# A change to a kernel

A Trainium2 kernel in raw Bass. Each change is traced through the code before it is run; then its result is given, and at the end why.

## The inputs

From the reference program:

~~~python
D_MODEL = 1024
BATCH = 1
SEQ = 1024
DEPTH = 1
DEC_BATCH = 8
DEC_SEQ = 1
PAST_LEN = 512
PAGE_SIZE = 128
HEAD_DIM = 64
DIL_GROUPS = ((128, 1), (512, 4), (2048, 16))
HEADS_PER_GROUP = 4
N_ATTN_HEADS = HEADS_PER_GROUP * len(DIL_GROUPS)
ATTN_W = N_ATTN_HEADS * HEAD_DIM
ATTN_OUT_W = HEADS_PER_GROUP * HEAD_DIM
STRIDE_STEPS = 128
CHUNK = 128
SG_GROUPS = 4
SG_GROUP_W = 128
SG_W = SG_GROUPS * SG_GROUP_W
D_FF = -(-8 * D_MODEL // (3 * 256)) * 256
IN_W = 3 * ATTN_W + 2 * SG_W + 2 * D_MODEL
EPS = 1e-6
SCALE = HEAD_DIM ** -0.5
NEG = -1e30
kernel_name = 'gated_dilated_attn_gmlp_decoder_step'
_drawn_inputs = setup_inputs
def setup_inputs(seed: int = 0) -> dict:
    key = jax.random.key(seed)
    ks = jax.random.split(key, 24)
    f32 = jnp.float32
    def nrm(k, shape, scale):
        return jax.random.normal(k, shape, f32) * scale
    def gain(k, shape):
        return 1.0 + 0.05 * jax.random.normal(k, shape, f32)
    cache_len = [min(w, PAST_LEN) for (w, _) in DIL_GROUPS]
    return {
        'x_prompt': nrm(ks[0], (BATCH, SEQ, D_MODEL), 1.0),
        'x_sample': nrm(ks[1], (DEC_BATCH, DEC_SEQ, D_MODEL), 1.0),
        'cache_win0': nrm(ks[2], (DEPTH, DEC_BATCH, cache_len[0], 2, HEADS_PER_GROUP, HEAD_DIM), 1.0),
        'cache_win1': nrm(ks[3], (DEPTH, DEC_BATCH, cache_len[1], 2, HEADS_PER_GROUP, HEAD_DIM), 1.0),
        'cache_win2': nrm(ks[4], (DEPTH, DEC_BATCH, cache_len[2], 2, HEADS_PER_GROUP, HEAD_DIM), 1.0),
        'g_mix_pre': gain(ks[5], (DEPTH, D_MODEL)),
        'g_mix_post': gain(ks[6], (DEPTH, D_MODEL)),
        'g_ffn_pre': gain(ks[7], (DEPTH, D_MODEL)),
        'g_ffn_post': gain(ks[8], (DEPTH, D_MODEL)),
        'w_in': nrm(ks[9], (DEPTH, D_MODEL, IN_W), D_MODEL ** -0.5),
        'ln_v_g': gain(ks[10], (DEPTH, SG_W)),
        'ln_v_b': nrm(ks[11], (DEPTH, SG_W), 0.02),
        'w_sg': nrm(ks[12], (DEPTH, SG_GROUPS, CHUNK, CHUNK), 0.5 * CHUNK ** -0.5),
        'b_sg': 1.0 + nrm(ks[13], (DEPTH, SG_GROUPS, CHUNK), 0.1),
        'w_proj_attn': nrm(ks[14], (DEPTH, ATTN_OUT_W, D_MODEL), ATTN_OUT_W ** -0.5),
        'w_proj_sg': nrm(ks[15], (DEPTH, SG_W, D_MODEL), SG_W ** -0.5),
        'w_out': nrm(ks[16], (DEPTH, D_MODEL, D_MODEL), D_MODEL ** -0.5),
        'w_gate': nrm(ks[17], (DEPTH, D_MODEL, D_FF), D_MODEL ** -0.5),
        'w_up': nrm(ks[18], (DEPTH, D_MODEL, D_FF), D_MODEL ** -0.5),
        'w_down': nrm(ks[19], (DEPTH, D_FF, D_MODEL), D_FF ** -0.5),
    }
def setup_inputs(seed=0):
    import zlib
    import numpy as np
    out = dict(_drawn_inputs(seed))
    spreads = {}
    factors = {'ln_v_b': 2.759}
    for name, (base, spread) in spreads.items():
        noise = np.random.default_rng([zlib.crc32(name.encode()), seed]).standard_normal(out[name].shape)
        drawn = base * np.exp(spread * noise) if base else spread * noise
        out[name] = __import__('jax').numpy.asarray(drawn.astype(out[name].dtype))
    for name, factor in factors.items():
        out[name] = (out[name] * factor).astype(out[name].dtype)
    return out
~~~

## The kernel

This version passes the check below. Parts that the changes do not touch are left out, as marked.

~~~python
from contextlib import ExitStack
import concourse.bass as bass
from concourse import mybir
ALU = mybir.AluOpType
ACT = mybir.ActivationFunctionType
F32 = mybir.dt.float32
F32R = mybir.dt.float32r
BF16 = mybir.dt.bfloat16
I32 = mybir.dt.int32
P = 128
D = 1024
KD = D // P
SEQ = 1024
NS = 8
NT = SEQ + NS
TG = NT // 3
HD = 64
SLOTS = 4
GROUPS = 3
AW = 768
SGW = 512
FF = 2816
KF = FF // P
U_COL, V_COL = 3 * AW, 3 * AW + SGW
GA_COL = 3 * AW + 2 * SGW
GB_COL = GA_COL + D
DIL = (1, 4, 16)
CKEYS = (128, 128, 32)
EPS = 1e-6
SCALE = HD ** -0.5
NEG = -1e30
STAGES = [("uv", 8, 8), ("qkv0", 9, 9), ("pb", 4, 8), ("gb0", 4, 4), ("qkv1", 9, 9), ("gb1", 4, 4),
          ("ga", 8, 8), ("pa", 2, 8), ("wo", 24, 0), ("ffn", 62, 80), ("tail", 6, 12)]
U0, M0 = {}, {}
_u = _m = 0
for _name, _nu, _nm in STAGES:
    U0[_name], M0[_name] = _u, _m
    _u += _nu
    _m += _nm
UNITS = _u
FG = 4
ROUNDS = KF // FG
RG = (0, 3 * P, 6 * P)
NG = (3 * P, 3 * P, NT - 6 * P)
UF = U0["ffn"] + 2
HEAD = [(0, 0, UF - 2), (0, 1, UF - 2), (1, 0, UF), (1, 1, UF), (1, 2, UF), (0, 2, UF + 2)]
# ... lines 47 to 52 stand in the diff
def rows_of(t):
    return P if t < 8 else NS
def gate_chunks(n):
    return range(0, KD) if n == 0 else range(5 * n + 3, 5 * n + 8)
def gates_done(n):
    return [c // KD for c in gate_chunks(n) if c % KD == KD - 1]
class Steps:
    def __init__(self, eng, sem):
        self.eng, self.sem, self.n, self.term = eng, sem, 0, 0
    def mark(self, ins):
        ins.then_inc(self.sem, 1)
        self.n += 1
    def link(self, ins):
        ins.then_inc(self.sem, 1)
        self.n += 1
        self.eng.wait_ge(self.sem, self.term + self.n)
    def enter(self, i, per):
        self.start, self.per, self.term = self.n, per, i * per
    def leave(self, rounds):
        assert self.n - self.start == self.per, (self.n - self.start, self.per)
        self.n, self.term = self.start + self.per * rounds, 0
def build(nc, A, O):
    ctx = ExitStack()
    sem = lambda name: ctx.enter_context(nc.semaphore(name))
    base = (nc.sbuf_base + 31) // 32 * 32
    RB = KD * NT * 4
    R = [base + RB * i for i in range(5)]
    W = base + 5 * RB
    R4 = base + 4 * RB
# ... lines 82 to 90 left out
    with ctx:
# ... lines 92 to 111 left out
        y2, _ = at("y2", [P, KD, NT], F32, R[3])
# ... lines 113 to 156 left out
        stat, _o = at("stat", [P, 64], F32, _o)
# ... lines 158 to 170 left out
        grow, _o = at("grow", [P, D], F32, _o)
        tA, _o = at("tA", [P, D], F32, _o)
        tB, _o = at("tB", [P, D], F32, _o)
# ... lines 174 to 180 left out
        tb = [(tA, tB, t1b), (t4a, t4b, t1a), (tA, tB, t1b)]
        tz = [at(f"tz{i}", [P, D], F32, R[1] + 4096 * i)[0] for i in range(3)]
        bank = [nc.alloc_psum_tensor(f"bank{i}", [P, 512], F32) for i in range(3)]
        psA = nc.alloc_psum_tensor("psA", [P, 512], F32)
        psB = nc.alloc_psum_tensor("psB", [P, 512], F32)
        psC = nc.alloc_psum_tensor("psC", [P, 512], F32)
        psT = [nc.alloc_psum_tensor(f"psT{i}", [P, 512], F32) for i in range(2)]
# ... lines 188 to 191 left out
        psZ = [psT, psR]
        psZ = [psZ[t % 2] for t in range(7)] + [bank[0:2], [bank[2], psC]]
# ... lines 194 to 225 left out
        xr_in, row_in = [sem(f"x_again{i}") for i in range(9)], sem("gain_row_landed")
# ... lines 227 to 232 left out
        z_turn, z_sq, z_v, z_sd, z_e, z_out = [sem("z_" + s) for s in ("turned", "squared", "var", "sd", "scaled", "stored")]
        z_s = [sem("z_done_dve"), sem("z_done_pool")]
# ... lines 235 to 237 left out
        tok = [slice(P * t, P * t + rows_of(t)) for t in range(9)]
# ... lines 239 to 241 left out
        def x_rows(t):
            return xn[:, t, :] if t < 8 else xs[0:NS, :]
# ... lines 244 to 247 left out
        def _(sp):
# ... lines 249 to 332 left out
            sp.wait_ge(s_oa, 2)
            sp.wait_ge(s_out, 48)
            sp.dma_start(xs[0:NS, :], x_s).then_inc(xr_in[8], 16)
            sp.dma_start(grow[:], A["g_mix_post"][0:1, :].broadcast_to([P, D])).then_inc(row_in, 16)
            for g in range(3):
                for h in range(2):
                    for q in range(4):
                        u = U0["wo"] + 8 * g + 4 * h + q
                        load_w(u, u % 2, chunks(A["w_out"][0], 256 * q, 2, 512 * h, 512), 2)
            wg, wu, wd = A["w_gate"][0], A["w_up"][0], A["w_down"][0]
            def load_pair(u, i, j):
                load_w(u, 0, chunks(wg, 0, 8, 512 * i + P * j, P), 8)
                load_w(u + 1, 1, chunks(wu, 0, 8, 512 * i + P * j, P), 8)
            def load_down(i):
                for j in range(4):
                    load_w(UF + 12 * i + 8 + j, j % 2,
                           wd[bass.ds(512 * i, 512), 256 * j:256 * j + 256].rearrange("(k p) c -> p k c", p=P), 4)
            for j, u in ((0, UF - 2), (1, UF), (0, UF + 2), (2, UF + 4), (3, UF + 6)):
                load_pair(u, 0, j)
            sp.wait_ge(x1_s, 9)
            sp.dma_start(grow[:], A["g_ffn_post"][0:1, :].broadcast_to([P, D])).then_inc(row_in, 16)
            load_down(0)
            with sp.Fori(1, ROUNDS) as i:
                for j in range(FG):
                    load_pair(UF + 12 * i + 2 * j, i, j)
                load_down(i)
            u = U0["tail"]
            for j in range(2):
                load_pair(u + 2 * j, ROUNDS, j)
# ... lines 362 to 372 stand in the diff
            sp.wait_ge(s_out, 48)
            sp.wait_ge(sgv_out, 16)
        @block.tensor
        def _(pe):
            mm = nc.tensor.matmul
            def turn(out, in_):
                k = in_.shape[0]
                return nc.tensor.transpose(out, in_, ident[0:k, 0:k])
            def product3(out, par, ws, hi, lo, k, tg, first, last):
                mm(out[:, 0:TG], w_hi[par][:, ws], hi[:, k, tgc[tg]], start=first, stop=False)
                mm(out[:, 0:TG], w_hi[par][:, ws], lo[:, k, tgc[tg]], start=False, stop=False)
                return mm(out[:, 0:TG], w_lo[par][:, ws], hi[:, k, tgc[tg]], start=False, stop=last)
            def job(m, par, b, tg, kc, width, hi, lo, out=None, wait=True, aside=None):
                if wait:
                    pe.wait_ge(free[tg], m + 1)
                for k in range(kc):
                    if aside and k in aside:
                        aside[k]()
                    ws = slice(width * k + P * b, width * k + P * b + P)
                    ins = product3(out or bank[tg], par, ws, hi, lo, k, tg, k == 0, k == kc - 1)
                return ins.then_inc(full[tg], 1)
            def unit(u, m, par, kc, hi, lo, before=None, after=None, aside=None):
                pe.wait_ge(w_lo_s, u + 1)
                mb_ = 8 // kc
                for b in range(mb_):
                    for tg in range(3):
                        if before and b == 0:
                            before(tg)
                        job(m + b, par, b, tg, kc, P * mb_, hi, lo, aside=aside(tg) if aside else None)
# ... lines 402 to 412 left out
            for step in (0, 1, 2, 3, "a", 4, "b", 5, 6, "c", 7, 8, "d", "e", "f"):
                if isinstance(step, str):
                    first_job("abcdef".index(step))
# ... lines 416 to 490 left out
            def attention(pair, U, M):
# ... lines 492 to 526 left out
                def pv(T, e):
# ... lines 528 to 536 left out
                    for kind, values in enumerate((near, far)):
                        for a, v in enumerate(values):
                            ins = mm(psS[e][0][:, 256 + HD * kind:256 + HD * kind + HD], prT[:, e, b, :], v,
# ... lines 540 to 600 left out
            def merge_step(pair, j, tg):
                if (j, tg) == (0, 1):
                    merge_near(pair)
                elif (j, tg) == (1, 0):
                    merge_place(pair)
                elif (j, tg) == (2, 1):
# ... lines 607 to 614 left out
            def sample_step(j, tg):
# ... lines 616 to 625 left out
                elif j == 5 and tg == 0:
# ... lines 627 to 634 left out
                elif j == 5 and tg == 1:
# ... lines 636 to 643 left out
                elif j == 6 and tg == 0:
# ... lines 645 to 684 left out
            def f_turn(g, k):
# ... lines 686 to 689 left out
                for i in range(3):
                    rows = rows_of(3 * g + i)
                    ins = turn(psT[k % 2][:, P * i:P * i + rows], tb[g][i][0:rows, P * k:P * k + P])
                ins.then_inc(f_t, 1)
            def wo_tile(g, h, q, i, par):
                t = 3 * g + i
                out = psY[h][i][0:rows_of(t), :]
# ... lines 697 to 702 left out
            for g in range(3):
                for n in range(8):
# ... lines 705 to 709 left out
                    for i in range(3):
                        if q == 0 and g:
                            pe.wait_ge(y_free[h], 3 * g - 2 + i)
                        elif q == 0 and h == 0:
# ... lines 714 to 717 left out
                        elif i == 2:
                            ins.then_inc(wo_unit, 1)
                        if g and (n, i) in F_TURNS:
                            f_turn(g - 1, F_TURNS.index((n, i)))
# ... lines 722 to 747 left out
                    pe.wait_ge(y_free[0], 7 + s)
                else:
                    wait_head(s - 3)
                f_job(bank[s % 3], u % 2, tg, ASIDE.get(s, {}))
            def gate_up(i, js):
                for j in js:
                    for e in range(2):
                        pe.wait_ge(w_lo_s, UF + 12 * i + 2 * j + e + 1)
                        for tg in range(3):
                            if isinstance(i, int) and i == 0 and (j, e) == (2, 0):
                                wait_head(9 + tg)
                            pe.wait_ge(free[tg], M0["ffn"] + 16 * i + 2 * j + e + 1)
                            f_job(bank[tg], e, tg)
            def down(i):
                for j in range(4):
                    pe.wait_ge(w_lo_s, UF + 12 * i + 8 + j + 1)
                    for b in range(2):
                        for tg in range(3):
                            if j == 0 and b == 0:
                                pe.wait_ge(ff_l, 12 * i + 9 + tg + 1)
                            pe.wait_ge(free[tg], M0["ffn"] + 16 * i + 8 + 2 * j + b + 1)
                            d_job(bank[tg], w_hi[j % 2], w_lo[j % 2], tg, 4,
                                  lambda k, b=b: slice(256 * k + P * b, 256 * k + P * b + P))
            gate_up(0, (2, 3))
            down(0)
            with pe.Fori(1, ROUNDS) as i:
                gate_up(i, range(FG))
                down(i)
            gate_up(ROUNDS, (0,))
# ... lines 777 to 783 stand in the diff
                ins.then_inc(z_turn, 1)
            for n, (kind, tg, b) in enumerate(TAIL):
                m = M0["tail"] + TAIL_AT[kind] + b
                if (kind, tg, b) == ("d", 1, 0):
                    z_turn_tile(0)
# ... lines 789 to 799 stand in the diff
                    k0, tg0, b0 = TAIL[n - 3]
                    pe.wait_ge(free[tg0], M0["tail"] + TAIL_AT[k0] + b0 + 2)
                if kind == "d":
                    pe.wait_ge(w_lo_s, U0["tail"] + 5 + b // 4)
                    if b == 0:
                        pe.wait_ge(ff_l, 12 * ROUNDS + 3 + tg + 1)
                    d_job(bank[n % 3], d_hi[b // 4], d_lo[b // 4], tg, 2,
                          lambda k, b=b: slice(512 * k + P * (b % 4), 512 * k + P * (b % 4) + P))
                else:
# ... lines 809 to 815 stand in the diff
        @block.scalar
        def _(act):
            fn = nc.scalar.activation
            act.dma_start(g_pre[:], A["g_mix_pre"][0:1, :].broadcast_to([P, D])).then_inc(gpre_in, 16)
            def split(u, par, m_used):
                act.wait_ge(w_in_s[par], 16 * (u // 2 + 1) if isinstance(u, int) else u)
                if m_used is not None:
                    act.wait_ge(full[2], m_used)
                fn(w_hi[par][:], w_raw[par][:], ACT.Copy).then_inc(w_hi_s, 1)
            def split_in(u0, per, i, j, m_used):
                u = u0 + j + 2
                par = u % 2
                if isinstance(i, int):
                    u += per * i
                    if u < UNITS:
                        split(u, par, m_used)
                    return
                act.wait_ge(w_in_s[par], 16 * (u // 2 + 1) + 8 * per * i)
                act.wait_ge(full[2], m_used)
                fn(w_hi[par][:], w_raw[par][:], ACT.Copy).then_inc(w_hi_s, 1)
            def square(t):
                src, rows = (xin[t], P) if t < 8 else (xins, NS)
                act.wait_ge(x_in[t], 16)
                if t >= 6:
                    act.wait_ge(x_sq, t - 5)
                fn(uv[0:rows, 2 + t % 6, 0:D], src[0:rows, :], ACT.Square, accum_out=stat[0:rows, t:t + 1]).then_inc(x_sq, 1)
            def x_high(t):
                n = P if t < 8 else NS
                act.wait_ge(x_t, t + 1)
                for a in range(2):
                    fn(h_hi[:, 4 * a:4 * a + 4, P * t:P * t + n], by4(psX[t % 2][a][:, :], n), ACT.Copy).then_inc(x_hi, 1)
# ... lines 847 to 850 left out
            def rms(t):
                rows = P if t < 8 else NS
                act.wait_ge(x_v, t + 1)
                fn(stat[0:rows, 18 + t:19 + t], stat[0:rows, 9 + t:10 + t], ACT.Sqrt).then_inc(x_sd, 1)
# ... lines 855 to 884 left out
            def qkv_copy(pair, j, tg):
# ... lines 886 to 891 left out
                elif j < 6:
# ... lines 893 to 901 left out
            def kv_copy(pair):
                for a in range(0, 10, 2):
                    act.wait_ge(kv_t, 10 * pair + a + 1)
                    out = vtok[:, 4 * a:4 * a + 4] if a < 6 else kst[:, 4 * (a - 6):4 * (a - 6) + 4]
                    fn(out, by4(psK[a % 4][:, :]), ACT.Copy).then_inc(kv_c[0], 1)
# ... lines 907 to 916 left out
            for j in range(9):
# ... lines 918 to 921 left out
                fn(stat[0:rows, 40:41], stat[0:rows, 39:40], ACT.Sqrt).then_inc(ln_sd, 1)
# ... lines 923 to 939 left out
            def attention(pair, U, M):
                def probs(T, e):
# ... lines 942 to 944 left out
                    for kind, cols in enumerate((slice(256 - n0, 256), slice(256, 256 + 2 * w))):
                        ins = fn(pr[:, e, cols], pr[:, e, cols], ACT.Exp, scale=SCALE, bias=st_at[:, kind, T, e:e + 1],
                                 accum_out=st_at[:, kind, T, 2 + e:3 + e])
                    ins.then_inc(at_p, 1)
                def copy0(T, e):
# ... lines 950 to 954 left out
                    fn(prT[:, e, 0:half, :], by4(psT[0][:, :])[:, 0:half], ACT.Copy).then_inc(at_c0, 1)
# ... lines 956 to 985 left out
            def merge_back(pair):
                for hh in range(2):
                    act.wait_ge(mg_o, 2 * pair + hh + 1)
                    fn(oaT[:, pair, 512 * hh:512 * hh + 512].rearrange("p (i r) -> p r i", r=4), by4(psR[hh][:, :]), ACT.Copy
                       ).then_inc(mg_done, 1)
            def merge_in(pair, j, tg):
                if (j, tg) == (0, 1):
                    merge_copy(pair)
                elif (j, tg) == (1, 1):
                    merge_exp(pair)
                elif (j, tg) == (2, 1):
# ... lines 997 to 1022 left out
            for j in range(8):
                for tg in range(3):
                    act.wait_ge(full[tg], M0["ga"] + j + 1)
                    fn(ga[:, j, tgc[tg]], bank[tg][:, 0:TG], ACT.Tanh, scale=0.5).then_inc(free[tg], 1)
                    if j == 5 and tg == 1:
                        act.wait_ge(s_ssr, 1)
                        fn(ssr[:, 0:312], ssr[:, 0:312], ACT.Exp, scale=SCALE, bias=stat[0:32, 53:54],
                           accum_out=stat[0:32, 54:55]).then_inc(s_exp, 1)
# ... lines 1031 to 1053 left out
            def y_first(g, i):
                t, rows, T = 3 * g + i, rows_of(3 * g + i), tb[g][i]
# ... lines 1056 to 1058 left out
                fn(T[0:rows, 512:D], bank[i][0:rows, :], ACT.Square, accum_out=stat[0:rows, i:i + 1])
                fn(T[0:rows, 0:512], bank[i][0:rows, :], ACT.Copy).then_inc(y_free[0], 1)
            def y_second(g):
                for i in range(3):
                    t, rows, T = 3 * g + i, rows_of(3 * g + i), tb[g][i]
                    act.wait_ge(y_full[1], t + 1)
                    act.wait_ge(y_free[0], t + 1)
                    fn(T[0:rows, 512:D], psY[1][i][0:rows, :], ACT.Square, accum_out=stat[0:rows, 3 + i:4 + i]).then_inc(y_sq, 1)
            def y_root(g):
                act.wait_ge(y_v, g + 1)
                fn(stat[:, 9:12], stat[:, 6:9], ACT.Sqrt, scale=1.0 / D, bias=stat[:, 62:63]).then_inc(y_sd, 1)
            def x1_square(g, i):
                t, rows = 3 * g + i, rows_of(3 * g + i)
                act.wait_ge(x1_s, t + 1)
                fn(tb[g][i][0:rows, :], x_rows(t), ACT.Square, accum_out=stat[0:rows, 15 + i:16 + i]).then_inc(x1_q, 1)
                act.wait_ge(x1_q, t + 1)
                fn(stat[0:rows, 18 + i:19 + i], stat[0:rows, 15 + i:16 + i], ACT.Sqrt, scale=1.0 / D, bias=stat[0:rows, 62:63]
                   ).then_inc(x1_sd, 1)
            def f_scale(g, i):
                t, rows = 3 * g + i, rows_of(3 * g + i)
                act.wait_ge(x1_r, t + 1)
                fn(tb[g][i][0:rows, :], x_rows(t), ACT.Copy, scale=stat[0:rows, 21 + i:22 + i]).then_inc(f_tok, 1)
# ... lines 1081 to 1164 left out
                u = UF + 12 * i + j + 2
                act.wait_ge(w_in_s[j % 2], 16 * ((UF + j + 2) // 2 + 1) + 96 * i)
                act.wait_ge(full[2], m + 1)
                fn(w_hi[j % 2][:], w_raw[j % 2][:], ACT.Copy).then_inc(w_hi_s, 1)
            def ffn_round(i, first):
                for j in range(first, FG):
                    m = M0["ffn"] + 16 * i + 2 * j
                    for tg in range(3):
                        silu(m, tg, bank[tg], 12 * i + 3 * j + tg - 2)
                    split_ff(i, 2 * j, m)
                    for tg in range(3):
                        a_high(m + 1, j, tg)
                    split_ff(i, 2 * j + 1, m + 1)
                for j in range(4):
                    split_ff(i, 8 + j, M0["ffn"] + 16 * i + 8 + 2 * j + 1)
            ffn_round(0, 2)
            with act.Fori(1, ROUNDS) as i:
                ffn_round(i, 0)
            M, G = M0["tail"], 12 * ROUNDS
            for tg in range(3):
                silu(M, tg, bank[tg], G + tg - 2)
            split_ff(ROUNDS, 0, M)
            for tg in range(3):
                a_high(M + 1, 0, tg)
            split_ff(ROUNDS, 1, M + 1)
            def split_down(j):
                act.wait_ge(w_in_s[j], 16 * ((U0["tail"] + 4) // 2 + 1))
                fn(d_hi[j][:], w_raw[j][:], ACT.Copy).then_inc(w_hi_s, 1)
            def at_bank(job):
# ... lines 1194 to 1221 stand in the diff
        def _(dve):
            v = nc.vector
            st = Steps(dve, dve_s)
            for tg in range(3):
                dve.sem_inc(free[tg], 1)
            dve.sem_inc(at_gu, 2)
            v.memset(stat[:, 62:63], EPS)
            def lo_split(u, par):
                dve.wait_ge(w_hi_s, u + 1)
                v.tensor_tensor(w_lo[par][:], w_raw[par][:], w_hi[par][:].bitcast(F32), ALU.subtract).then_inc(w_lo_s, 1)
            def lo_in(u0, per, i, j):
                par = (u0 + j) % 2
                u = u0 + j + 2 + per * i
                if not isinstance(u, int) or u < UNITS:
                    lo_split(u, par)
            def x_low(t):
                n = P if t < 8 else NS
                for a in range(2):
                    dve.wait_ge(x_hi, 2 * t + a + 1)
                    hi = h_hi[:, 4 * a:4 * a + 4, P * t:P * t + n].bitcast(F32)
                    ins = v.tensor_tensor(h_lo[:, 4 * a:4 * a + 4, P * t:P * t + n], by4(psX[t % 2][a][:, :], n), hi, ALU.subtract)
                    if a == 0:
                        st.link(ins)
                ins.then_inc(x_lo, 1)
            def mean_square(t):
                rows = P if t < 8 else NS
                dve.wait_ge(x_sq, t + 1)
                v.tensor_scalar(stat[0:rows, 9 + t:10 + t], stat[0:rows, t:t + 1], 1.0 / D, EPS, ALU.mult, ALU.add
                                ).then_inc(x_v, 1)
            mean_square(0)
            for t in range(9):
                src, rows = (xin[t], P) if t < 8 else (xins, NS)
                dve.wait_ge(x_sd, t + 1)
                st.link(v.reciprocal(stat[0:rows, 27 + t:28 + t], stat[0:rows, 18 + t:19 + t]))
# ... lines 1256 to 1258 left out
                v.tensor_scalar(src[0:rows, :], src[0:rows, :], stat[0:rows, 27 + t:28 + t], None, ALU.mult).then_inc(x_h, 1)
# ... lines 1260 to 1265 left out
            st.link(v.tensor_single_scalar(iom[:], iot[:], 3, ALU.bitwise_and))
            v.tensor_scalar(m_far[:, 1, :], iom[:], 0.0, NEG, ALU.is_gt, ALU.mult).then_inc(far_s, 1)
# ... lines 1268 to 1270 left out
            def kv_copy(pair):
                if pair:
                    dve.wait_ge(kv_d, 16 * 26)
                for a in range(1, 10, 2):
# ... lines 1275 to 1277 left out
                    v.tensor_copy(out, by4(psK[a % 4][:, :])[:, 0:n]).then_inc(kv_c[1], 1)
            dve.wait_ge(small_in, 96)
            for c in range(9):
                n = P if c < 8 else NS
                dve.wait_ge(ln_t, c + 1)
                st.link(v.bn_stats(stat[0:n, 30:36], psT[0][0:n, :]))
                st.link(v.bn_aggr(stat[0:n, 36:38], stat[0:n, 30:36]))
                v.tensor_scalar(stat[0:n, 39:40], stat[0:n, 37:38], EPS, None, ALU.add).then_inc(ln_var, 1)
                dve.wait_ge(ln_sd, c + 1)
                st.link(v.reciprocal(stat[0:n, 41:42], stat[0:n, 40:41]))
                if c:
                    dve.wait_ge(ln_mix, c)
                st.link(v.tensor_scalar(vt[0:n, :], psT[0][0:n, :], stat[0:n, 36:37], stat[0:n, 41:42], ALU.subtract, ALU.mult))
                st.link(v.tensor_tensor(vt[0:n, :], vt[0:n, :], lnvg[0:n, :], ALU.mult))
                v.tensor_tensor(vt[0:n, :], vt[0:n, :], lnvb[0:n, :], ALU.add).then_inc(ln_n, 1)
                dve.wait_ge(ln_n, c + 1)
                if c == 8:
                    for g in range(4):
                        st.link(v.tensor_scalar(vw[:, P * g:P * g + P], vt[0:NS, P * g:P * g + P], w00[:, g:g + 1],
                                                w00[:, 4 + g:5 + g], ALU.mult, ALU.add))
# ... lines 1298 to 1301 left out
                if c < 8:
                    st.link(v.tensor_tensor(mixt[:], by4(psA[:, :]), bsg[:], ALU.add))
                    v.tensor_tensor(mixt[:], mixt[:], uv[:, 0:4, cols], ALU.mult).then_inc(ln_o, 1)
                else:
                    v.tensor_tensor(mixt[:, :, 0:n], by4(psA[:, :], n), uv[:, 0:4, cols], ALU.mult).then_inc(ln_o, 1)
# ... lines 1307 to 1316 left out
            def attention(pair, U, M):
                def maxima(T, e):
# ... lines 1319 to 1322 left out
                    v.memset(stat[:, 63:64], 0.0)
                    def add_max(out, in0, in1, accum):
                        return v.tensor_tensor_reduce(out, in0, in1, 1.0, NEG, ALU.add, ALU.max, accum)
                    st.mark(add_max(pr[:, e, 256:256 + 2 * w].rearrange("p (g i) -> p g i", g=2),
                                    psS[e][1][:, 0:2 * w].rearrange("p (g i) -> p g i", g=2), m_far[:, :, 256 - w:256],
                                    mx[:, e, 1:2]))
                    st.link(add_max(pr[:, e, 256 - n0:256], psS[e][0][:, 256 - n0:256], m_far[:, 0, 256 - n0:256],
                                    mx[:, e, 0:1]))
                    v.tensor_scalar(st_at[:, :, T, e], mx[:, e, :], -SCALE, None, ALU.mult).then_inc(at_m, 1)
                def copy1(T, e):
# ... lines 1333 to 1337 left out
                    v.tensor_copy(prT[:, e, half:nb, :], by4(psT[1][:, :])[:, 0:nb - half]).then_inc(at_c1, 1)
                def gated(q):
                    part = mb[:, 4 * pair + q // 3, tgc[q % 3]]
                    dve.wait_ge(free[q % 3], M + q // 3 + 2)
                    v.scalar_tensor_tensor(part, gt[:, q % 2, :], 1.0, part, ALU.add, ALU.mult).then_inc(at_gu, 1)
# ... lines 1343 to 1376 left out
            def merge_weights(pair):
                dve.wait_ge(mg_p, 2 * pair + 1)
                st.link(v.tensor_copy(sn[:].rearrange("p t c -> p (t c)"), psC[:, 0:32]))
                st.link(v.tensor_tensor(wt[:, 0], sn[:, :, 0:2], st_at[:, 1, :, 0:2], ALU.min))
                st.mark(v.tensor_tensor(wt[:, 1], wt[:, 0], sn[:, :, 0:2], ALU.subtract))
                v.tensor_tensor(wt[:, 2], wt[:, 0], st_at[:, 1, :, 0:2], ALU.subtract).then_inc(mg_r, 1)
            def merge_sum(pair):
                dve.wait_ge(mg_e, pair + 1)
                st.mark(v.tensor_tensor(wt[:, 0], wt[:, 1], sn[:, :, 2:4], ALU.mult))
                st.link(v.tensor_tensor(wt[:, 3], wt[:, 2], st_at[:, 1, :, 2:4], ALU.mult))
                st.link(v.tensor_tensor(wt[:, 0], wt[:, 0], wt[:, 3], ALU.add))
                st.link(v.reciprocal(wt[:, 3], wt[:, 0]))
                st.mark(v.tensor_tensor(wt[:, 1], wt[:, 1], wt[:, 3], ALU.mult))
                st.link(v.tensor_tensor(wt[:, 2], wt[:, 2], wt[:, 3], ALU.mult))
                def spread(kind, t0, n):
                    return wt[:, 1 + kind, t0:t0 + n, :].rearrange("p t e -> p (t e)").unsqueeze(2).broadcast_to([P, 2 * n, HD])
                def heads(x):
                    return x.rearrange("p t (e d) -> p (t e) d", e=2)
                st.mark(v.tensor_tensor(heads(ob[:, 1]), heads(ob[:, 1]), spread(1, 0, 8), ALU.mult))
                dve.wait_ge(mg_p, 2 * pair + 2)
                for a in range(2):
                    ins = v.tensor_tensor(heads(ob[:, 0, 4 * a:4 * a + 4]),
                                          psT[a][:, :].rearrange("p (t d) -> p t d", d=HD), spread(0, 4 * a, 4), ALU.mult)
                    if a == 0:
                        st.mark(ins)
                st.link(ins)
                v.tensor_tensor(ob[:, 1], ob[:, 1], ob[:, 0], ALU.add).then_inc(mg_w, 1)
# ... lines 1404 to 1415 left out
            st.link(v.memset(qz[:], 0.0))
            for p in range(2):
                for e in range(2):
                    hd = slice(HD * e, HD * e + HD)
                    st.link(v.tensor_copy(qz[hd, p, :, :, e], sqkv[hd, p, 0:3, :]))
# ... lines 1421 to 1430 left out
            def k_scores(kk):
# ... lines 1432 to 1437 left out
                v.tensor_tensor(kq[0:ck, kk % 2, :], kraw[0:ck, kk % 2, :], qb[0:ck, kk % 2, :], ALU.mult).then_inc(s_kq, 1)
                dve.wait_ge(s_kq, kk + 1)
                v.tensor_reduce(sst[0:ck, 0, 32 * g + 4 * n:32 * g + 4 * n + 4],
                                kq[0:ck, kk % 2, :].rearrange("p (s d) -> p s d", d=HD), mybir.AxisListType.X, ALU.add
# ... lines 1442 to 1444 left out
            for j in range(8):
# ... lines 1446 to 1449 left out
                if j == 5:
# ... lines 1451 to 1454 left out
                    st.link(v.tensor_copy(ssr[:, 0:288], psC[0:32, 0:288]))
                    st.link(v.tensor_tensor(ssr[:, 288:312], psC[0:32, 288:312], smask[:].rearrange("p g n -> p (g n)"), ALU.add))
                    st.link(v.reduce_max(stat[0:32, 55:56], ssr[:, 0:312], mybir.AxisListType.X))
                    v.tensor_scalar(stat[0:32, 53:54], stat[0:32, 55:56], -SCALE, None, ALU.mult).then_inc(s_ssr, 1)
                    dve.wait_ge(s_exp, 1)
                    st.link(v.reciprocal(stat[0:32, 56:57], stat[0:32, 54:55]))
                    v.tensor_scalar(ssr[:, 0:312], ssr[:, 0:312], stat[0:32, 56:57], None, ALU.mult).then_inc(s_pn, 1)
# ... lines 1462 to 1478 left out
            def merge_product(k):
# ... lines 1480 to 1483 left out
                v.scalar_tensor_tensor(pt[:, 2 * (k % 2), :], ga[:, m, tgc[tg]], 1.0, bank[tg][:, 0:TG], ALU.add, ALU.mult
                                       ).then_inc(free[tg], 1)
            merge_product(0)
            for k in range(24):
# ... lines 1488 to 1493 left out
                v.scalar_tensor_tensor(pt[:, 2 * (k % 2) + 1, :], pt[:, 2 * (k % 2), :], 0.5, mb[:, m, tgc[tg]], ALU.mult, ALU.add
# ... lines 1495 to 1500 left out
            def y_var(g):
                dve.wait_ge(y_sq, 3 * g + 3)
                v.tensor_tensor(stat[:, 6:9], stat[:, 0:3], stat[:, 3:6], ALU.add).then_inc(y_v, 1)
            def y_factor(g):
                dve.wait_ge(y_sd, g + 1)
                st.link(v.reciprocal(stat[:, 12:15], stat[:, 9:12]))
            def x1_term(g, i):
                t, rows, T = 3 * g + i, rows_of(3 * g + i), tb[g][i]
                if t == 0:
                    dve.wait_ge(row_in, 16)
                r = stat[0:rows, 12 + i:13 + i]
                st.mark(v.scalar_tensor_tensor(T[0:rows, 0:512], T[0:rows, 0:512], r, grow[0:rows, 0:512], ALU.mult, ALU.mult))
                v.scalar_tensor_tensor(T[0:rows, 512:D], psY[1][i][0:rows, :], r, grow[0:rows, 512:D], ALU.mult, ALU.mult
                                       ).then_inc(y_free[1], 1)
            def x1_add(g, i):
                t, rows, T = 3 * g + i, rows_of(3 * g + i), tb[g][i]
                dve.wait_ge(xr_in[t], 16)
                dve.wait_ge(y_free[1], t + 1)
                v.tensor_tensor(x_rows(t), x_rows(t), T[0:rows, :], ALU.add).then_inc(x1_s, 1)
            def x1_factor(g, i):
                t, rows = 3 * g + i, rows_of(3 * g + i)
                dve.wait_ge(x1_sd, t + 1)
                v.reciprocal(stat[0:rows, 21 + i:22 + i], stat[0:rows, 18 + i:19 + i]).then_inc(x1_r, 1)
            def f_low(g, k):
                dve.wait_ge(f_h, 8 * g + k + 1)
                v.scalar_tensor_tensor(f_lo[g][:, k, :], psT[k % 2][:, 0:NG[g]], gains[:, k:k + 1],
                                       f_hi[g][:, k, :].bitcast(F32), ALU.mult, ALU.subtract).then_inc(f_l, 1)
            def product(m, tg, src):
                dve.wait_ge(full[tg], m + 1)
                dve.wait_ge(free[tg], m + 1)
                v.tensor_tensor(sg[:, tgf[tg]], src[:, 0:NG[tg]], sg[:, tgf[tg]], ALU.mult).then_inc(free[tg], 1)
            def y2_add(m, c, tg, src, first=False):
                dve.wait_ge(full[tg], m + 1)
                part = y2[:, c, tgf[tg]]
                if first:
                    v.tensor_copy(part, src[:, 0:NG[tg]]).then_inc(free[tg], 1)
                else:
                    v.tensor_tensor(part, part, src[:, 0:NG[tg]], ALU.add).then_inc(free[tg], 1)
# ... lines 1539 to 1592 left out
            lo_out(29)
            lo_out(30)
            head_product(11)
            lo_out(31)
            def ffn_round(i, first):
                for j in range(first, FG):
                    lo_split(UF + 12 * i + 2 * j + 2, 0)
                    for tg in range(3):
                        product(M0["ffn"] + 16 * i + 2 * j + 1, tg, bank[tg])
                    lo_split(UF + 12 * i + 2 * j + 3, 1)
                for j in range(4):
                    for b in range(2):
                        for tg in range(3):
                            y2_add(M0["ffn"] + 16 * i + 8 + 2 * j + b, 2 * j + b, tg, bank[tg],
                                   isinstance(i, int) and i == 0)
                    lo_split(UF + 12 * i + 8 + j + 2, j % 2)
            ffn_round(0, 2)
            with dve.Fori(1, ROUNDS) as i:
                ffn_round(i, 0)
            M, U = M0["tail"], U0["tail"]
            lo_split(U + 2, 0)
            for tg in range(3):
                product(M + 1, tg, bank[tg])
            lo_split(U + 3, 1)
            def lo_down(j):
                dve.wait_ge(w_hi_s, U + 5 + j)
                v.tensor_tensor(d_lo[j][:], w_raw[j][:], d_hi[j][:].bitcast(F32), ALU.subtract).then_inc(w_lo_s, 1)
            def at_bank(job):
                return bank[TAIL.index(job) % 3]
# ... lines 1622 to 1668 stand in the diff
            st = Steps(pool, pool_s)
            st.link(g_.memset(ident[:], 0.0))
            g_.affine_select(out=ident[:], in_=ident[:], compare_op=ALU.not_equal, fill=1.0, base=0, pattern=[[-1, P]],
                             channel_multiplier=1).then_inc(ident_s, 1)
            pool.wait_ge(gpre_in, 16)
            for t in range(9):
                src, rows = (xin[t], P) if t < 8 else (xins, NS)
                pool.wait_ge(x_sq, t + 1)
                g_.tensor_tensor(src[0:rows, :], src[0:rows, :], g_pre[0:rows, :], ALU.mult).then_inc(x_g, 1)
            pool.wait_ge(small_in, 96)
            for g in range(4):
                g_.affine_select(out=wsg[:, g, :], in_=wsg[:, g, :], compare_op=ALU.is_ge, fill=0.0, base=0,
                                 pattern=[[-1, P]], channel_multiplier=1).then_inc(tril_s, 1)
            def keep(t, base_, pattern, mult):
                return g_.affine_select(out=t, in_=t, compare_op=ALU.is_ge, fill=NEG, base=base_, pattern=pattern,
                                        channel_multiplier=mult)
            g_.iota(iot[:], pattern=[[-1, 256]], base=P, channel_multiplier=1).then_inc(iota_s, 1)
            st.link(g_.memset(m_far[:, 0, :], 0.0))
            st.link(keep(m_far[:, 0, :], P, [[-1, 256]], 1))
            st.link(keep(m_far[:, 0, :], 0, [[1, 256]], -1))
            pool.wait_ge(far_s, 1)
            keep(m_far[:, 1, :], P, [[-1, 256]], 1).then_inc(masks_s, 1)
            pool.wait_ge(kv_d, 16 * 52)
            pool.wait_ge(at_pv, 32)
            st.link(g_.memset(smask[:], 0.0))
            st.link(g_.affine_select(out=smask[:], in_=smask[:], compare_op=ALU.is_ge, fill=NEG, base=0,
                                     pattern=[[0, 3], [-4, NS]], channel_multiplier=1))
            g_.affine_select(out=smask[:], in_=smask[:], compare_op=ALU.is_ge, fill=NEG, base=3,
                             pattern=[[0, 3], [4, NS]], channel_multiplier=-1).then_inc(masks_s, 1)
            for k in range(24):
                pool.wait_ge(m_h, k + 1)
                g_.tensor_tensor(m_lo[:, k // 3, tgc[k % 3]], pt[:, 2 * (k % 2) + 1, :],
                                 m_hi[:, k // 3, tgc[k % 3]].bitcast(F32), ALU.subtract).then_inc(m_l, 1)
            def a_low(j, tg, g3):
                pool.wait_ge(ff_h, g3 + 1)
                g_.tensor_tensor(a_lo[:, j, tgf[tg]], sg[:, tgf[tg]], a_hi[:, j, tgf[tg]].bitcast(F32),
                                 ALU.subtract).then_inc(ff_l, 1)
            for n, (j, tg, u) in enumerate(HEAD):
                a_low(j, tg, n)
            for j in range(2, FG):
                for tg in range(3):
                    a_low(j, tg, 3 * j + tg)
            with pool.Fori(1, ROUNDS) as i:
                for j in range(FG):
                    for tg in range(3):
                        a_low(j, tg, 12 * i + 3 * j + tg)
# ... lines 1715 to 1721 stand in the diff
                a_low(1, tg, 12 * ROUNDS + 3 + tg)
                if tg:
# ... lines 1724 to 1730 stand in the diff
_OUTS = [("y_prompt", (1, SEQ, D)), ("y_sample", (NS, 1, D)),
         ("kv_prompt_g0", (1, 1, 128, 2, 4, HD)), ("kv_prompt_g1", (1, 1, 512, 2, 4, HD)),
         ("kv_prompt_g2", (1, 1, 1024, 2, 4, HD)), ("kv_sample_g0", (1, NS, 1, 2, 4, HD)),
         ("kv_sample_g1", (1, NS, 1, 2, 4, HD)), ("kv_sample_g2", (1, NS, 1, 2, 4, HD)),
         ("sg_v_sample", (1, NS, 1, SGW))]
def kernel(**inputs):
    import numpy as _np
    import concourse.bacc as _bacc
    from concourse.bass_utils import run_bass_kernel_spmd as _run
    nc = _bacc.Bacc("TRN2", target_bir_lowering=False, num_devices=1)
    arrays, A, O = {}, {}, {}
    for name in _INS:
        a = _np.ascontiguousarray(inputs[name])
        arrays[f"in_{name}"] = a
        A[name] = nc.dram_tensor(f"in_{name}", a.shape, mybir.dt.from_np(a.dtype), kind="ExternalInput").ap()
    for name, shape in _OUTS:
        O[name] = nc.dram_tensor(f"out_{name}", shape, F32, kind="ExternalOutput").ap()
    build(nc, A, O)
    r = _run(nc, [arrays], core_ids=[0])
    return tuple(r.results[0][f"out_{name}"] for name, _ in _OUTS)
~~~

## The check

Each version is built for the chip and then run in the instruction-level simulator with its race detector on. The run must end, and the outputs must be finite and agree with the reference within bounds. A version can fail by a data race, a semaphore race, a deadlock, NaN or inf, wrong values, a read of memory that it has not written, or a refusal by the build. The simulator fills memory that was never written with NaN and refuses most reads of bytes that still belong to an earlier tile.

## Change 1, to the kernel above

~~~diff
--- before.py
+++ after.py
@@ -47,6 +47,7 @@
 TAIL = ([("g", 0, 0), ("u", 0, 0), ("g", 1, 0)] + [("d", 0, b) for b in range(8)] + [("u", 1, 0)]
         + [("d", 1, b) for b in range(8)] + [("g", 2, 0), ("u", 2, 0)] + [("d", 2, b) for b in range(8)])
 TAIL_AT = {"g": 2, "u": 3, "d": 4}
+Z_ORDER = (0, 1, 2, 3, 4, 5, 8, 6, 7)
 def head_at(s):
     j, tg, u = HEAD[s // 2]
     return j, tg, u + s % 2, 2 * sum(1 for x in HEAD[:s // 2] if x[1] == tg) + s % 2
@@ -362,11 +363,11 @@
             for j in range(2):
                 load_w(u + 4 + j, j, chunks(wd, 512 * ROUNDS, 2, 512 * j, 512), 2)
             yp = O["y_prompt"][0].rearrange("(t p) d -> t p d", p=P)
-            for t in range(9):
-                if t == 7:
-                    sp.wait_ge(z_s[0], 1)
+            for t in Z_ORDER:
+                if t >= 7:
+                    sp.wait_ge(z_s[0], 9 - t)
                 else:
-                    sp.wait_ge(z_s[1], min(t + 1, 8))
+                    sp.wait_ge(z_s[1], t + 1)
                 sp.dma_start(yp[t] if t < 8 else O["y_sample"].rearrange("b s d -> (b s) d"), x_rows(t)).then_inc(z_out, 16)
             sp.wait_ge(z_out, 144)
             sp.wait_ge(kv_d, 16 * 52)
@@ -777,7 +778,7 @@
             def z_turn_tile(t):
                 pe.wait_ge(free[t // 3], M0["tail"] + 13)
                 if 2 <= t < 7:
-                    pe.wait_ge(z_e, t - 1)
+                    pe.wait_ge(z_e, t - 1 if t < 6 else 5)
                 rows = rows_of(t)
                 for k in range(KD):
                     ins = turn(psZ[t][k // 4][0:rows, P * (k % 4):P * (k % 4) + P], y2[:, k, tok[t]])
@@ -789,11 +790,10 @@
                     z_turn_tile(1)
                 elif (kind, tg, b) == ("d", 1, 5):
                     z_turn_tile(2)
+                elif (kind, tg, b) == ("u", 2, 0):
+                    z_turn_tile(3)
                 elif (kind, tg, b) == ("d", 2, 0):
-                    z_turn_tile(3)
                     z_turn_tile(4)
-                elif (kind, tg, b) == ("d", 2, 6):
-                    z_turn_tile(5)
                 if n < 3:
                     pe.wait_ge(free[n], M0["tail"] + 3)
                 else:
@@ -809,7 +809,7 @@
                     par = "gu".index(kind)
                     pe.wait_ge(w_lo_s, U0["tail"] + 3 + par)
                     f_job(bank[n % 3], par, tg)
-            for t in (6, 7, 8):
+            for t in (5, 8, 6, 7):
                 z_turn_tile(t)
         def by4(ps, n=P):
             return ps.rearrange("p (k n) -> p k n", k=4)[:, :, 0:n]
@@ -1194,28 +1194,31 @@
                 return bank[TAIL.index(job) % 3]
             def z_square(t):
                 rows = rows_of(t)
-                act.wait_ge(z_turn, t + 1)
+                act.wait_ge(z_turn, Z_ORDER.index(t) + 1)
                 for a in range(2):
                     c = 24 + 5 * (t % 3) + a
                     fn(y2[0:rows, 4 * a:4 * a + 4, P * min(t, 7):P * min(t, 7) + P], by4(psZ[t][a][0:rows]), ACT.Square,
                        accum_out=stat[0:rows, c:c + 1]).then_inc(z_sq, 1)
             def z_root(t):
                 rows, c = rows_of(t), 24 + 5 * (t % 3)
-                act.wait_ge(z_v, t + 1)
+                act.wait_ge(z_v, Z_ORDER.index(t) + 1)
                 fn(stat[0:rows, c + 3:c + 4], stat[0:rows, c + 2:c + 3], ACT.Sqrt, scale=1.0 / D, bias=stat[0:rows, 62:63]
                    ).then_inc(z_sd, 1)
             for tg in range(3):
                 silu(M + 2, tg, at_bank(("g", tg, 0)), G + 3 + tg - 2)
                 if tg == 0:
                     split_down(0)
+                elif tg == 2:
+                    z_square(3)
                 a_high(M + 3, 1, tg)
                 if tg == 0:
                     split_down(1)
-                else:
-                    for t in (3 * tg - 3, 3 * tg - 2, 3 * tg - 1):
+                elif tg == 1:
+                    for t in (0, 1, 2):
                         z_square(t)
                         z_root(t)
-            for t in (6, 7, 8):
+            z_root(3)
+            for t in (4, 5, 8, 6, 7):
                 z_square(t)
                 z_root(t)
         @block.vector
@@ -1622,47 +1625,74 @@
             def y2_last(tg, bs):
                 for b in bs:
                     y2_add(M + 4 + b, b, tg, at_bank(("d", tg, b)))
-            def z_scaled(t):
+            def z_var(t):
                 rows, c = rows_of(t), 24 + 5 * (t % 3)
-                T = [tA, tB][t % 2] if t < 6 else tz[t - 6]
-                dve.wait_ge(z_sq, 2 * t + 2)
+                dve.wait_ge(z_sq, 2 * Z_ORDER.index(t) + 2)
                 v.tensor_tensor(stat[0:rows, c + 2:c + 3], stat[0:rows, c:c + 1], stat[0:rows, c + 1:c + 2], ALU.add
                                 ).then_inc(z_v, 1)
-                dve.wait_ge(z_sd, t + 1)
-                st.link(v.reciprocal(stat[0:rows, c + 4:c + 5], stat[0:rows, c + 3:c + 4]))
-                if t == 0:
-                    dve.wait_ge(row_in, 32)
-                if 2 <= t < 6:
-                    dve.wait_ge(z_s[1], t - 1)
-                for a in range(2):
-                    ins = v.scalar_tensor_tensor(T[0:rows, 512 * a:512 * a + 512], psZ[t][a][0:rows, :], stat[0:rows, c + 4:c + 5],
-                                                 grow[0:rows, 512 * a:512 * a + 512], ALU.mult, ALU.mult)
-                    if a == 0:
-                        st.mark(ins)
-                ins.then_inc(z_e, 1)
+            def z_half(t, a):
+                rows, c, n = rows_of(t), 24 + 5 * (t % 3), Z_ORDER.index(t)
+                T = [tA, tB][t % 2] if t < 6 else tz[t - 6]
+                if a == 0:
+                    dve.wait_ge(z_sd, n + 1)
+                    st.link(v.reciprocal(stat[0:rows, c + 4:c + 5], stat[0:rows, c + 3:c + 4]))
+                    if t == 0:
+                        dve.wait_ge(row_in, 32)
+                    if 2 <= t < 6:
+                        dve.wait_ge(z_s[1], t - 1)
+                ins = v.scalar_tensor_tensor(T[0:rows, 512 * a:512 * a + 512], psZ[t][a][0:rows, :], stat[0:rows, c + 4:c + 5],
+                                             grow[0:rows, 512 * a:512 * a + 512], ALU.mult, ALU.mult)
+                if a == 0:
+                    st.mark(ins)
+                else:
+                    ins.then_inc(z_e, 1)
+            def z_scaled(t):
+                z_half(t, 0)
+                z_half(t, 1)
+            def z_sum(t):
+                dve.wait_ge(z_e, Z_ORDER.index(t) + 1)
+                v.tensor_tensor(x_rows(t), x_rows(t), tz[t - 6][0:rows_of(t), :], ALU.add).then_inc(z_s[0], 1)
             product(M + 3, 0, at_bank(("u", 0, 0)))
             lo_down(0)
             lo_down(1)
             y2_last(0, range(8))
             product(M + 3, 1, at_bank(("u", 1, 0)))
             y2_last(1, range(0, 3))
-            z_scaled(0)
+            z_var(0)
             y2_last(1, range(3, 4))
-            z_scaled(1)
-            y2_last(1, range(4, 8))
+            z_half(0, 0)
+            y2_last(1, range(4, 5))
+            z_half(0, 1)
+            z_var(1)
+            y2_last(1, range(5, 6))
+            z_half(1, 0)
+            y2_last(1, range(6, 7))
+            z_half(1, 1)
+            y2_last(1, range(7, 8))
+            z_var(2)
             z_scaled(2)
+            z_var(3)
             product(M + 3, 2, at_bank(("u", 2, 0)))
-            y2_last(2, range(0, 3))
-            z_scaled(3)
+            y2_last(2, range(0, 2))
+            z_half(3, 0)
+            y2_last(2, range(2, 3))
+            z_half(3, 1)
             y2_last(2, range(3, 5))
-            z_scaled(4)
-            y2_last(2, range(5, 8))
+            z_var(4)
+            y2_last(2, range(5, 7))
+            z_half(4, 0)
+            y2_last(2, range(7, 8))
+            z_half(4, 1)
+            z_var(5)
             z_scaled(5)
+            z_var(8)
+            z_scaled(8)
+            z_var(6)
+            z_sum(8)
             z_scaled(6)
+            z_var(7)
             z_scaled(7)
-            dve.wait_ge(z_e, 8)
-            v.tensor_tensor(x_rows(7), x_rows(7), tz[1][:], ALU.add).then_inc(z_s[0], 1)
-            z_scaled(8)
+            z_sum(7)
         @block.gpsimd
         def _(pool):
             g_ = nc.gpsimd
@@ -1715,7 +1745,7 @@
             for tg in range(3):
                 a_low(0, tg, 12 * ROUNDS + tg)
             def z_add(t):
-                pool.wait_ge(z_e, t + 1)
+                pool.wait_ge(z_e, Z_ORDER.index(t) + 1)
                 T = [tA, tB][t % 2] if t < 6 else tz[t - 6]
                 g_.tensor_tensor(x_rows(t), x_rows(t), T[0:rows_of(t), :], ALU.add).then_inc(z_s[1], 1)
             for tg in range(3):
@@ -1724,7 +1754,6 @@
                     for t in range(3 * tg - 3, 3 * tg):
                         z_add(t)
             z_add(6)
-            z_add(8)
 _INS = ["x_prompt", "x_sample", "cache_win0", "cache_win1", "cache_win2", "g_mix_pre", "g_mix_post", "g_ffn_pre",
         "g_ffn_post", "w_in", "ln_v_g", "ln_v_b", "w_sg", "b_sg", "w_proj_attn", "w_proj_sg", "w_out", "w_gate",
         "w_up", "w_down"]
~~~

### Trace

1. Hunks, in order.
- H1: adds Z_ORDER = (0,1,2,3,4,5,8,6,7); the positions of tiles 8, 6, 7 are 6, 7, 8.
- H2 (SP): output DMAs in Z_ORDER; tiles 7 and 8 wait on z_s[0] at 9−t, the rest on z_s[1] at t+1.
- H3 (PE): z_e wait in z_turn_tile is 5 for t=6.
- H4 (PE): turn 3 moves to ("u",2,0), turn 4 stays at ("d",2,0), turn 5 leaves the loop.
- H5 (PE): final turns 5, 8, 6, 7.
- H6 (ACT): z_turn and z_v waits by position; z_square(3) goes between silu and a_high of tg 2; tail order 4, 5, 8, 6, 7.
- H7 (DVE): z_var, z_half, z_sum split out and interleaved with y2_last; DVE now adds tile 8.
- H8 (POOL): z_e wait by position; z_add(8) removed.

2. TAIL indices: g0=0, u0=1, g1=2, d0=3..10, u1=11, d1=12..19, g2=20, u2=21, d2=22..29. Job n uses bank[n%3] and waits until job n−3 is freed. psZ: even t<7 psT, odd t<7 psR, 7 bank[0:2], 8 bank[2] and psC.

3. Counts. PE turns come in the order 0,1,2,3,4,5,8,6,7. ACT squares: 0,1,2,3,4,5,8,6,7, and roots likewise. DVE z_var and the z_e increments follow the same order. So every Z_ORDER.index count names the intended tile.
- z_s[1]: POOL adds 0..6, reaching 7; SP's highest wait is 7 at t=6.
- z_s[0]: z_sum(8) gives 1 = 9−8, z_sum(7) gives 2 = 9−7.
- POOL z_add(6) waits z_e≥8, which is tile 6. PE t=6 waits z_e≥5, tile 4, the last psT user.
- z_out still totals 9×16 = 144.

4. Is there a cycle during group 1? PE turns tile 0 before job 12; ACT squares it after a_high(1). DVE: b0..2 (jobs 12–14), z_var(0), b3, z_half(0,0) needing root 0, which needs only z_v≥1. z_half(0,1) follows b4 (job 16). The diff context shows turn 2 before job 17, waiting z_e≥1. Job 16 is issued earlier and needs job 13 freed, so z_e=1 arrives. The position of turn 1 falls just above the printed hunk; it precedes turn 2 and has no z_e wait. z_var(1) then needs square 1, ready after root 0. b5 follows. ACT square 2 waits z_turn≥3, met. No cycle.

5. Boundary into group 2. Turn 3 precedes job 21 and waits free[1]≥M+13 (d1 b7 added) and z_e≥2 (z_half(1,1), before b7). Both come before z_var(2). z_half(2,0) waits z_s[1]≥1: POOL's z_add(0) follows a_low(1,1) and z_e≥1. ACT: root 2, silu(2) on job 20, square 3 (z_turn≥4), a_high. DVE z_var(3) needs z_sq≥8, then product of job 21, then a_high can go, then root 3. POOL adds 0..2 need z_e≤3, all before a_low(1,2). Turn 4 before job 22 waits z_e≥3, given by z_scaled(2). The chain advances.

6. Group 2. z_half(3,0) needs root 3, which follows a_high(2), and z_s[1]≥2. z_var(4) after b4 needs square 4, which follows root 3 and turn 4. z_half(4,0) waits z_s[1]≥3. PE after job 29: turn 5 waits z_e≥4 (z_half(3,1)); turn 8 waits free[2]≥M+13, the add of b7; turn 6 waits z_e≥5. z_half(5,0) waits z_s[1]≥4, POOL add 3, needing z_e≥4. z_sum(8) waits z_e≥7, z_sum(7) z_e≥9. All reachable; no deadlock.

7. PSUM. Turn 8 writes bank[2] and psC. bank[2] last held job 29, read by the add that brings free[2] to M+13. Turn 7 writes bank[0:2], jobs 27, 28, read by earlier DVE adds behind the same count. Turn 5 overwrites psR after z_half(3,1); ACT's square 3 precedes that through z_sq, z_v, z_sd. The Trainium skill page PSUM — Partial Sum Buffer states that ACT and DVE reads of one bank also collide; z_half(t,0) waits z_sd, which follows both squares of t, so they stay apart.

8. stat columns c = 24+5(t%3): tiles {0,3,6} use 24..28, {1,4,7} 29..33, {2,5,8} 34..38. Tiles 5 and 8 are now adjacent on the same columns. ACT: square 5, root 5, square 8, root 8.
- Square 8 writes c, c+1, read by z_var(5). `act.wait_ge(z_v, ...)` in root 5 (z_v≥6) precedes it. Closed.
- z_var(8) writes c+2 (36), read by root 5; DVE has waited z_sd≥6 in z_half(5,0). Closed.
- Root 8 writes c+3, read by reciprocal 5; root 8 waits z_v≥7 from z_var(8), issued after the `st.link` on that reciprocal. Closed.
- Reciprocal 8 writes stat[0:8, 38], which z_half(5,0) and z_half(5,1) read as pointer scalar on rows 0..127.

9. That last pair. DVE order: half(5,0) with `st.mark(ins)`, half(5,1) with `then_inc(z_e, 1)`, z_var(8), `dve.wait_ge(z_sd, 7)`, reciprocal. DVE makes no wait on z_e or dve_s in between. The available chain is z_var(8) completing, z_v≥7, root 8, z_sd≥7, reciprocal. Neither root 8 nor square 8 waits on anything covering z_e≥6: turn 8 follows turn 5, which saw only z_e≥4. The order therefore rests on z_var(8)'s completion implying that half(5,1) has read. The PSUM page calls the VectorE queue strict FIFO; the Trainium skill page VectorE: DVE Perf Modes says the next op does not start until the pipe empties, and warns that this does not make a read-after-write safe. This pair is a write after a read, with z_var(8) and a round trip through ACT between them. The reads are finished by then. Before the change the same-column pairs had an `st.link` between them for the first half only; for 5 and 8, the reciprocal of tile 7 was linked, again a later DVE completion standing in for the z_e instruction. The ordering holds through the semaphore chain on a later in-order instruction.

10. Other column reuse. Square 3 writes 24, 25 after root 2, long after z_var(0). Square 6 follows root 8. Reciprocal 3, 4, 6, 7 each have an intervening linked reciprocal after the earlier tile's halves.

11. y2 as scratch. Square 8 writes y2 rows 0:8, columns 896:1024 (`min(t, 7)`), the token columns of tile 7. Formerly square 8 came after turn 7. Now it waits only z_turn≥7, which is turn 8; turns 6 and 7 are issued afterwards. Turn 7 reads `y2[:, k, tok[7]]` = columns 896:1024, all partitions, k=0..7. Its waits: free[2] only, since `2 <= t < 7` excludes 7. Turn 6 waits z_e≥5, unrelated to square 8. So ACT writes y2[0:8, 0:8, 896:1024] with nothing ordering it against PE's read for tile 7. This is a race on every schedule, and it overwrites live y2 data of tile 7 with squares.

12. Remaining. Square t for t≤7 writes its own already turned columns; square 7 follows square 8 on ACT. z_sum(8) reads tz[2] after its own z_e≥7 wait; xs is stored after z_s[0]≥1. Operands stay legal: one PSUM input each, SBUF inputs from partition 0.

13. Forecast. No deadlock or count error turned up. The unordered write by square 8 against the read by turn 7 in y2 is certain, and the race detector should report it before the outputs are compared; corrupted y_prompt values would come second.

Verdict before the run: it fails with a data race (chance of passing: 4 in 100).

### Result

The version failed with a data race.

~~~text
RaceCondition: Single-core race (core 0)
WRITE(y2_76) without proper synchronization with prior op READ(y2_76) which is PE instruction #9580, but this WRITE is only synchronized with PE instructions through #9569.
Prior Instruction I-8085 :  PE Matmult out=[dt.float32@bank0_set+256:[[512, 128], [1, 128]]] in=[dt.float32@ident_122_set:[[128, 128], [1, 128]], dt.float32@y2_76_set+2960:[[8256, 128], [1, 128]]] start_tensor_calc=True stop_tensor_calc=True is_transpose=True tile_size=(128, 128) tile_position=(0, 0) 
Current Instruction I-9764 : ACT Activation wait:S[z_turned]>=7 out=[dt.float32@y2_76_set+896:[[8256, 8], [1032, 4], [1, 128]], dt.float32@stat_124_set+34:[[64, 8], [1, 1]]] in=[dt.float32@bank2_set:[[512, 8], [1, 512]], 0, 1, 0] func=ActivationFunctionType.Square  update:S[z_squared]++1
~~~

## Trying a fix

Step 11 found this fault. I-9764 is the square of tile 8: its wait is z_turned at 7 and its output starts at y2 column 896. I-8085 is a read for turn 7, at 2960 = 2·1032 + 896, so k = 2. PE #9580 lies beyond #9569, the last instruction covered. A repair must give tile 8 scratch columns already turned; delaying the square until turn 7 would undo the new order.

~~~diff
--- before.py
+++ after.py
@@ -1198,5 +1198,5 @@
                 for a in range(2):
                     c = 24 + 5 * (t % 3) + a
-                    fn(y2[0:rows, 4 * a:4 * a + 4, P * min(t, 7):P * min(t, 7) + P], by4(psZ[t][a][0:rows]), ACT.Square,
+                    fn(y2[0:rows, 4 * a:4 * a + 4, P * (t % 8):P * (t % 8) + P], by4(psZ[t][a][0:rows]), ACT.Square,
                        accum_out=stat[0:rows, c:c + 1]).then_inc(z_sq, 1)
             def z_root(t):
~~~

Tiles 0 to 7 keep their columns, and tile 8 takes 0 to 127. Turn 0 precedes turn 8, whose count the square awaits, and square 0 was covered by z_v at 1 through z_var(0). No count or space changes. The remaining risk is a fault hidden behind this one, chiefly reciprocal 8 writing stat column 38 after both halves of tile 5; the chain through z_var(8), z_v and z_sd should order it. Chance of passing: 87 in 100.

The patched version passed the check.

The pass confirms that columns 0:128 are a safe dump for tile 8 under the check. It does not prove single hunks, and the patched version was not run on a chip. The patch cures the fault, adds no wait and gives up no part of the change. The try's "would undo the new order" is false: a square 8 that waited for turn 7 would leave the order of tiles standing on every engine and lose only its overlap with turns 6 and 7. Its "must" is too strict for the same reason: a wait for `z_turn` ≥ 9 would also order the write after the read.

## Why change 1 failed

The rule comes from the code and the Trainium skill page Trainium Architecture — The Big Picture: engines are ordered only by semaphores, so a scratch write must wait for the last reader of those bytes. Before the change square 8 waited for `z_turn` ≥ 9, which covered turn 7. A chip would be harmed too: whenever the write lands first, turn 7 reads squares in place of y2 values, and y_prompt changes (not run).

The trace in hindsight. Step 11 decided it. Its overwrite of live data depends on timing: in this run the k=2 read came before the write, and wrong values were not shown.

Step 7 rested on left-out earlier users of psR and psC. Step 9 closed the stat column 38 reuse by inference and omitted the cited page's remark that an op not held starts earlier. The patched version keeps those lines, so the simulator accepts them and the waits of steps 3 to 6; that settles nothing about the chip. The last comparison in step 9 is false: the old code had `dve.wait_ge(z_e, 8)` before `z_scaled(8)`, so both halves of tile 5 were covered by an explicit wait, and the change removed that cover. The words "for the first half only" are false too. For the other same-column pairs the second half was covered as well: by the wait on `z_s[1]` in the scaling of tiles 2 to 5, since each `z_add` waits for `z_e`, and for tiles 4 and 7 by the wait for `z_e` ≥ 5 before turn 6. The change keeps those waits.

To carry over. When tiles are reordered and waits are renumbered by position, check every scratch output that aliases another tile's data, such as a clamped index like `min(t, 7)`. The waits ahead of the write must still cover the last reader of those bytes, or the scratch must move to bytes whose last reader and last writer they do cover, as in the patch.
